# Residual split of the expert input tiles in the scatter phase moved from GpSimd to VectorE, with the one-hot batch loop regrouped by token block

A Trainium2 kernel in raw Bass, reviewed for correctness before it was run.

## The reference

~~~python
import math
import jax, jax.numpy as jnp
from jax import lax
import numpy as np
D_MODEL = 1024
BATCH = 1
SEQ = 512
DEPTH = 1
CHUNK = 64
D_MIX = D_MODEL
D_POOL = D_MIX // 2
D_LRU = D_MIX - D_POOL
POOL_WINDOWS = (2, 4, 8, 16)
POOL_GROUPS = len(POOL_WINDOWS)
POOL_GW = D_POOL // POOL_GROUPS
LRU_HEADS = 8
LRU_HD = D_LRU // LRU_HEADS
CONV_W = 4
LRU_C = 8.0
PEER_HEADS = 8
PEER_NKEYS = 128
PEER_N = PEER_NKEYS * PEER_NKEYS
PEER_DKEY = 256
PEER_TOPK = 16
PEER_BLOCK = 128
LN_EPS = 1e-5
ALPHA = (2.0 * DEPTH) ** 0.25
BETA = (8.0 * DEPTH) ** -0.25
kernel_name = "hybrid_pool_rglru_peer_deepnorm_adaln"
def layer_norm(x, g, b):
    xf = x.astype(jnp.float32)
    mu = jnp.mean(xf, axis=-1, keepdims=True)
    var = jnp.mean(jnp.square(xf - mu), axis=-1, keepdims=True)
    y = (xf - mu) * lax.rsqrt(var + LN_EPS)
    return (y * g.astype(jnp.float32) + b.astype(jnp.float32)).astype(x.dtype)
def pool_mixer(p, w_grp, scale):
    B, S, _ = p.shape
    pf = p.astype(jnp.float32).reshape(B, S, POOL_GROUPS, POOL_GW)
    cs = jnp.cumsum(pf, axis=1)
    count = jnp.arange(1, S + 1, dtype=jnp.float32)
    outs = []
    for g, w in enumerate(POOL_WINDOWS):
        cg = cs[:, :, g]
        lag = jnp.pad(cg[:, :S - w], ((0, 0), (w, 0), (0, 0)))
        mean = (cg - lag) / jnp.minimum(count, float(w))[None, :, None]
        outs.append(mean - pf[:, :, g])
    y = jnp.stack(outs, axis=2).astype(p.dtype)
    y = jnp.einsum('bsgi,gij->bsgj', y, w_grp).reshape(B, S, D_POOL)
    return y * scale
def _lin_rec_combine(left, right):
    a1, b1 = left
    a2, b2 = right
    return a1 * a2, a2 * b1 + b2
def rglru_mixer(xr, yg, conv_w, conv_b, wa, ba, wx, bx, lam):
    B, S, _ = xr.shape
    xc = lax.conv_general_dilated(xr, conv_w, window_strides=(1,), padding=((CONV_W - 1, 0),),
                                  dimension_numbers=('NWC', 'WIO', 'NWC'),
                                  feature_group_count=D_LRU) + conv_b
    xh = xc.reshape(B, S, LRU_HEADS, LRU_HD)
    r = jax.nn.sigmoid(jnp.einsum('bshi,hij->bshj', xh, wa) + ba).reshape(B, S, D_LRU)
    i = jax.nn.sigmoid(jnp.einsum('bshi,hij->bshj', xh, wx) + bx).reshape(B, S, D_LRU)
    log_a = -LRU_C * jax.nn.softplus(-lam.astype(jnp.float32)) * r.astype(jnp.float32)
    a = jnp.exp(log_a)
    b = jnp.sqrt(-jnp.expm1(2.0 * log_a)) * (i * xc).astype(jnp.float32)
    _, h = lax.associative_scan(_lin_rec_combine, (a, b), axis=1)
    return h.astype(xr.dtype) * jax.nn.gelu(yg)
def peer(h, w_q, k1, k2, u, v):
    B, S, D = h.shape
    T = B * S
    half = PEER_DKEY // 2
    hf = h.reshape(T, D)
    q = (hf @ w_q).reshape(T, PEER_HEADS, PEER_DKEY).astype(jnp.float32)
    q = (q - jnp.mean(q, -1, keepdims=True)) * lax.rsqrt(jnp.var(q, -1, keepdims=True) + LN_EPS)
    s1 = jnp.einsum('thd,nd->thn', q[..., :half], k1.astype(jnp.float32))
    s2 = jnp.einsum('thd,nd->thn', q[..., half:], k2.astype(jnp.float32))
    v1, i1 = lax.top_k(s1, PEER_TOPK)
    v2, i2 = lax.top_k(s2, PEER_TOPK)
    cand = (v1[..., :, None] + v2[..., None, :]).reshape(T, PEER_HEADS, PEER_TOPK * PEER_TOPK)
    vs, j = lax.top_k(cand, PEER_TOPK)
    e = (jnp.take_along_axis(i1, j // PEER_TOPK, axis=-1) * PEER_NKEYS
         + jnp.take_along_axis(i2, j % PEER_TOPK, axis=-1))
    g = jax.nn.softmax(vs, axis=-1).astype(h.dtype)
    nb = T // PEER_BLOCK
    hk = PEER_HEADS * PEER_TOPK
    xb_all = hf.reshape(nb, PEER_BLOCK, D)
    eb_all = e.reshape(nb, PEER_BLOCK, hk)
    gb_all = g.reshape(nb, PEER_BLOCK, hk)
    def block(args):
        xb, eb, gb = args
        act = jax.nn.gelu(jnp.einsum('td,tkd->tk', xb, u[eb]))
        return jnp.einsum('tk,tkd->td', gb * act, v[eb])
    out = lax.map(block, (xb_all, eb_all, gb_all))
    return out.reshape(B, S, D)
def setup_inputs(seed: int = 0) -> dict:
    key = jax.random.key(seed)
    ks = jax.random.split(key, 32)
    f32 = jnp.float32
    D = D_MODEL
    L = DEPTH
    def nrm(k, shape, s):
        return jax.random.normal(k, shape, f32) * s
    gate_slots = jnp.repeat(jnp.array([0.0, 0.0, 1.0, 0.0, 0.0, 1.0], f32), D)
    a_c = jax.random.uniform(ks[15], (L, D_LRU), f32, 0.9, 0.999)
    a0 = a_c ** (1.0 / LRU_C)
    return {
        "x": nrm(ks[0], (BATCH, SEQ, D), 1.0),
        "c": nrm(ks[1], (BATCH, D), 1.0),
        "ln0_g": 1.0 + nrm(ks[2], (D,), 0.02),
        "ln0_b": nrm(ks[3], (D,), 0.02),
        "ada_w": nrm(ks[4], (L, D, 6 * D), 0.2 * D ** -0.5),
        "ada_b": gate_slots + nrm(ks[5], (L, 6 * D), 0.02),
        "w_in": nrm(ks[6], (L, D, D_POOL + 2 * D_LRU), D ** -0.5),
        "pool_w": nrm(ks[7], (L, POOL_GROUPS, POOL_GW, POOL_GW), POOL_GW ** -0.5),
        "pool_scale": 1.0 + nrm(ks[8], (L, D_POOL), 0.02),
        "conv_w": nrm(ks[9], (L, CONV_W, 1, D_LRU), CONV_W ** -0.5),
        "conv_b": nrm(ks[10], (L, D_LRU), 0.02),
        "lru_wa": nrm(ks[11], (L, LRU_HEADS, LRU_HD, LRU_HD), LRU_HD ** -0.5),
        "lru_ba": nrm(ks[12], (L, LRU_HEADS, LRU_HD), 0.02),
        "lru_wx": nrm(ks[13], (L, LRU_HEADS, LRU_HD, LRU_HD), LRU_HD ** -0.5),
        "lru_bx": nrm(ks[14], (L, LRU_HEADS, LRU_HD), 0.02),
        "lru_lambda": jnp.log(a0) - jnp.log1p(-a0),
        "w_out": nrm(ks[16], (L, D_MIX, D), BETA * D_MIX ** -0.5),
        "ln1_g": 1.0 + nrm(ks[17], (L, D), 0.02),
        "ln1_b": nrm(ks[18], (L, D), 0.02),
        "peer_wq": nrm(ks[19], (L, D, PEER_HEADS * PEER_DKEY), D ** -0.5),
        "peer_k1": nrm(ks[20], (L, PEER_NKEYS, PEER_DKEY // 2), (PEER_DKEY // 2) ** -0.5),
        "peer_k2": nrm(ks[21], (L, PEER_NKEYS, PEER_DKEY // 2), (PEER_DKEY // 2) ** -0.5),
        "peer_u": nrm(ks[22], (L, PEER_N, D), D ** -0.5),
        "peer_v": nrm(ks[23], (L, PEER_N, D), BETA),
        "ln2_g": 1.0 + nrm(ks[24], (L, D), 0.02),
        "ln2_b": nrm(ks[25], (L, D), 0.02),
    }
def reference(x, c, ln0_g, ln0_b, ada_w, ada_b, w_in, pool_w, pool_scale, conv_w, conv_b,
              lru_wa, lru_ba, lru_wx, lru_bx, lru_lambda, w_out, ln1_g, ln1_b,
              peer_wq, peer_k1, peer_k2, peer_u, peer_v, ln2_g, ln2_b):
    x = layer_norm(x, ln0_g, ln0_b)
    cond = jax.nn.silu(c)
    for l in range(DEPTH):
        mod = cond @ ada_w[l] + ada_b[l]
        sh1, sc1, g1, sh2, sc2, g2 = [m[:, None, :] for m in jnp.split(mod, 6, axis=-1)]
        h = x * (1.0 + sc1) + sh1
        z = h @ w_in[l]
        zp = z[..., :D_POOL]
        zx = z[..., D_POOL:D_POOL + D_LRU]
        zg = z[..., D_POOL + D_LRU:]
        y_pool = pool_mixer(zp, pool_w[l], pool_scale[l])
        y_lru = rglru_mixer(zx, zg, conv_w[l], conv_b[l], lru_wa[l], lru_ba[l],
                            lru_wx[l], lru_bx[l], lru_lambda[l])
        y = jnp.concatenate([y_pool, y_lru], axis=-1) @ w_out[l]
        x = layer_norm(ALPHA * x + g1 * y, ln1_g[l], ln1_b[l])
        h = x * (1.0 + sc2) + sh2
        y = peer(h, peer_wq[l], peer_k1[l], peer_k2[l], peer_u[l], peer_v[l])
        x = layer_norm(ALPHA * x + g2 * y, ln2_g[l], ln2_b[l])
    return x
_drawn_inputs = setup_inputs
def setup_inputs(seed=0):
    import zlib
    import numpy as np
    out = dict(_drawn_inputs(seed))
    spreads = {}
    factors = {'lru_ba': 19.445, 'lru_bx': 5.725, 'ln2_g': 8.167, 'ln2_b': 8.021, 'pool_scale': 2.791}
    for name, (base, spread) in spreads.items():
        noise = np.random.default_rng([zlib.crc32(name.encode()), seed]).standard_normal(out[name].shape)
        drawn = base * np.exp(spread * noise) if base else spread * noise
        out[name] = __import__('jax').numpy.asarray(drawn.astype(out[name].dtype))
    for name, factor in factors.items():
        out[name] = (out[name] * factor).astype(out[name].dtype)
    return out
~~~

## The kernel before

This version passed the check below.

Parts that the change does not touch are left out, as marked.

~~~python
from contextlib import ExitStack
import concourse.bass as bass
from concourse import mybir
from concourse.alu_op_type import AluOpType as ALU
F32 = mybir.dt.float32
F32R = mybir.dt.float32r
F16 = mybir.dt.float16
U32 = mybir.dt.uint32
ACT = mybir.ActivationFunctionType
AX = mybir.AxisListType
P = 128
D = 1024
KD = D // P
S = 512
TB = S // P
NMOD = 6
WINDOWS = (2, 4, 8, 16)
NG = len(WINDOWS)
CONV_W = 4
H = 8
DK = 256
NK = 128
K = 16
PICKS = H * K
CHUNK_C = 512
PIECES = ([("ada", j) for j in range(4)] + [("win", 1), ("ada", 4), ("ada", 5), ("win", 0), ("ada", 6), ("ada", 7)]
          + [("win", 2), ("ada", 8), ("ada", 9), ("wout", 0), ("wout", 1), ("ada", 10)]
          + [("wq", 0), ("ada", 11), ("wq", 1), ("wq", 2), ("wq", 3)])
GATE_PIECES = (4, 5, 10, 11)
SLOTS = 4
SLOT_OF = [n % SLOTS for n in range(len(PIECES) - 5)] + [0, 3, 1, 2, 3]
CAND_A = 4 * K
CAND = CAND_A + (K - 4) * 4
LN_EPS = 1e-5
ALPHA = 2.0 ** 0.25
LRU_C = 8.0
DROPPED = -3.0e38
PAD_P = max(WINDOWS)
PAD_C = 4
NT = NK
GT = 2
RT = 2 * GT
OUTS = 2 * TB
TOK = 2
PAIRS = 4
BATCH = PAIRS * TOK
BUFS = 4
STAGE_T = 64
NST = S // STAGE_T
T_TURN, T_RANK, T_SCATTER, T_STORE = 22, 24, 4 * TB, 8
T_EARLY = T_RANK + T_SCATTER + T_STORE
GATE_UP = 2.0 ** 15
COLS = {}
# ... lines 54 to 59 left out
NCOLS = _n
ROWS = ("ln0_g", "ln0_b", "ln1_g", "ln1_b", "ln2_g", "ln2_b", "gate1_b", "gate2_b")
FIN_POOL = 3
BANKS_X = (2, 3, 4, 5)
BANKS_H = (4, 5, 0, 1)
NZ = 12
Y_BANKS = 6
BANKS_RANK = (7, 1)
BANKS_SCATTER = (7, 6)
AT_SCORES = (6, 12)
AT_EXP = 20
C_ID, C_IOTA, C_ONE, C_MEAN, C_EPS, C_CNT = 0, P, 2 * P, 3 * P, 3 * P + 1, 3 * P + 2
NCONST = C_CNT + NG * PAD_P
# ... lines 73 to 79 left out
def build(nc, x, cols, rows, consts, ada_w, w_in, w_out, wq, pool_w, wa, wx, k1t, k2t, ut, v, out):
    ctx = ExitStack()
    with ctx:
        def sb(name, shape, dt=F32):
            return ctx.enter_context(nc.sbuf_tensor(name, shape, dt))
        def sem(name):
            return ctx.enter_context(nc.semaphore(name))
        gates = nc.dram_tensor("gates_dram", [NT // 2, P, NST, 2 * STAGE_T], F32, kind="Internal").ap()
        early = nc.dram_tensor("early_dram", [T_EARLY, P, S], F32, kind="Internal").ap()
        bank = [ctx.enter_context(nc.psum_tensor(f"bank{i}", [P, 512], F32)) for i in range(8)]
# ... lines 90 to 107 left out
        ARENA = 23552
        wbuf = before.enter_context(nc.sbuf_tensor("wbuf", [P, SLOTS * KD * CHUNK_C], F32))
        arena = before.enter_context(nc.sbuf_tensor("arena", [P, ARENA], F32))
        before.close()
        u_raw = sb("u_raw", [P, RT, KD, P])
        v_raw = sb("v_raw", [P, RT, D])
        early_in = sb("early_in", [P, RT, S])
# ... lines 115 to 118 left out
        w_full = sb("w_full", [P, GT, S])
        u_hi, u_lo = (sb(n, [P, GT, KD, P], F32R) for n in ("u_hi", "u_lo"))
        h_lo = sb("h_lo", [P, KD, S], F32R)
        gelu_out = sb("gelu_out", [P, GT, S])
# ... lines 123 to 153 left out
        AFTER_Z = (8192 + 5120)
# ... lines 155 to 166 left out
        key_of = tail[:, :key_words].bitcast(F16).rearrange("p (i t) -> p i t", t=TOK)
        hot_at = ([tail[:, key_words + n * hot_words:key_words + (n + 1) * hot_words] for n in range(BUFS)]
                  + [acc[:, n, :] for n in range(BUFS)])
        hot = [a.bitcast(F16).rearrange("p (n q i t) -> p n q i t", n=2, q=PAIRS, t=TOK) for a in hot_at]
        onehot = hot[:2] + hot[BUFS:BUFS + 2]
        gate = hot[2:BUFS] + hot[BUFS + 2:]
        wT = tail[:, key_words + BUFS * hot_words:key_words + BUFS * hot_words + S]
        iT, wThl = (arena[:, a:a + S].bitcast(F16).rearrange("p (b n t) -> p b n t", n=2, t=BATCH)
                    for a in (ARENA - 2 * S, ARENA - S))
        i1T, i2T, wTh, wTl = iT[:, :, 0], iT[:, :, 1], wThl[:, :, 0], wThl[:, :, 1]
        s_x = [sem(f"x_landed{n}") for n in range(TB)]
        s_piece = [sem(f"piece_landed{n}") for n in range(SLOTS)]
# ... lines 179 to 197 left out
        (s_hmean, s_centre, s_qmm, s_qev, s_smm, s_sev, s_routed, s_e1e2, s_qsd,
         s_shift, s_exp, s_wt, s_hot, s_scmm, s_scev) = (
            sem(n) for n in (
                "head_mean_ready", "wq_centred", "q_summed", "q_ready", "scores_summed", "scores_ready",
                "scores_ranked", "experts_ready",
                "q_sd_ready", "values_shifted", "exp_ready", "weights_ready",
                "onehots_ready", "scatter_bank_full", "scatter_bank_read"))
        s_hhi, s_hlo, s_uhi, s_ulo, s_vhi, s_vlo, s_whi, s_wlo, s_keyof = (
            sem(n) for n in ("h_hi_ready", "h_lo_ready", "u_hi_ready", "u_lo_ready", "v_hi_ready", "v_lo_ready",
                             "weighted_hi_ready", "weighted_lo_ready", "key_table_ready"))
# ... lines 208 to 212 left out
        s_wthi, s_wtlo = sem("weights_hi_ready"), sem("weights_lo_ready")
        s_onehot = sem("index_onehots_ready")
        s_cv, s_cl, s_cs, s_cf, s_ff = (sem(n) for n in ("vector_step", "route_step", "softmax_step",
                                                   "final_step", "final_stats"))
# ... lines 217 to 234 left out
        def weights(n):
# ... lines 236 to 239 left out
            return piece("wq", h // 2)[:, :, at:at + P]
        def of_batch(tables, n):
            return (tables[:, bass.ds(n, 1)].rearrange("p b n (q t) -> p (b n) q t", q=PAIRS).unsqueeze(3)
                    .to_broadcast([P, 2, PAIRS, P, TOK]))
        block = ctx.enter_context(nc.Block())
        @block.sync
        def _(sp):
# ... lines 247 to 255 left out
            def load_u(i, c):
                tile = i * RT + (c + RT)
                sp.wait_ge(s_ulo, i * RT + (c + 1))
                sp.dma_start(u_raw[:, c % RT:c % RT + 1], ut[bass.ds(tile, 1)]
                             .rearrange("a p k n -> p a k n")).then_inc(s_u[c % RT], 16)
            def store_early(i, c):
# ... lines 262 to 266 left out
            for s in range(RT):
                sp.dma_start(u_raw[:, s], ut[s]).then_inc(s_u[s], 16)
            with sp.Fori(0, T_RANK // RT) as i:
                for s in range(RT):
                    load_u(i, s)
                    store_early(i, s)
            with sp.Fori(0, TB) as i:
                for s in range(RT):
                    load_u(i, T_RANK + s)
                    if s % 2:
                        block_of = i * 2 + s // 2
                        sp.wait_ge(s_scev, i * (P // 4) + (4 + (s // 2 + 1) * STAGE_T // 4))
                        sp.dma_start(gates[:, :, bass.ds(block_of, 1), :].rearrange("g p a n -> p g a n"),
                                     stage[s // 2].rearrange("p (g j a) t -> p g a (j t)", j=2, a=1)
                                     ).then_inc(s_stage[s // 2], 16)
                    store_early(i, T_RANK + s)
            sp.wait_ge(s_stage[0], 16 * (TB + 1))
            for s in range(2):
                sp.dma_start(v_raw[:, s, :], v[s]).then_inc(s_v[s], 16)
            for s in range(T_STORE):
                load_u(0, T_RANK + T_SCATTER + s)
                store_early(0, T_RANK + T_SCATTER + s)
                if s < RT:
                    sp.dma_start(early_in[:, s, :], early[s]).then_inc(s_early[s], 16)
# ... lines 291 to 299 left out
            def load(i, with_u, with_early):
                for s in range(RT):
# ... lines 302 to 313 left out
                    if s % 2:
                        g = s // 2
                        sp.dma_start(gate_in[:, g:g + 1].rearrange("p a b j t -> p a (b j t)"),
                                     gates[bass.ds(pair, 1)].rearrange("a p b n -> p a (b n)")
                                     ).then_inc(s_g[g], 16)
            with sp.Fori(0, T_EARLY // RT - 1) as i:
                load(i, False, True)
            load(T_EARLY // RT - 1, False, False)
            with sp.Fori(T_EARLY // RT, NT // RT - 1) as i:
                load(i, True, False)
            for tb in range(TB):
# ... lines 325 to 328 left out
        def _(pool):
# ... lines 330 to 351 left out
                else:
                    pool.wait_ge(s_x0mul, TB * nth + tb + 1)
                    pool.tensor_tensor(xt[:, tb, :], xt[:, tb, :], row_b[:, :], ALU.add).then_inc(s_x0, 1)
            pool.wait_ge(s_piece[3], 16)
            load_rows("ln0_g", "ln0_b")
            load_gate_bias("gate1_b")
            def lo_weights(n):
                pool.wait_ge(s_wthi, n + 1)
                pool.tensor_tensor(u_lo[:, n % 2], weights(n), u_hi[:, n % 2].bitcast(F32), ALU.subtract
                                   ).then_inc(s_wtlo, 1)
            lo_weights(0)
            lo_weights(1)
            for n in range(2 * TB):
                affine(0, n)
                lo_weights(n + 2)
            for n in range(2 * TB + 2, NZ):
                lo_weights(n)
            pool.wait_ge(s_x0, TB)
            load_rows("ln1_g", "ln1_b")
            pool.wait_ge(s_sig, 8)
            for c in range(4):
                pool.tensor_tensor(gi[:, c, :], gi[:, c, :], xc[:, c, :], ALU.mult).then_inc(s_ix, 1)
            def centre(h):
                pool.wait_ge(s_hmean, h + 1)
                w = piece("wq", h // 2)[:, :, (h % 2) * DK:(h % 2 + 1) * DK]
                pool.tensor_tensor(w, w, hmean[:, h, :].unsqueeze(2).to_broadcast([P, KD, DK]), ALU.add
                                   ).then_inc(s_centre, 1)
            centre(0)
            pool.wait_ge(s_ymm, 2 * TB)
            pool.wait_ge(s_yres, 2 * TB)
            load_gate_bias("gate2_b")
            pool.dma_start(keys[:, 0, :], k1t).then_inc(s_keys, 16)
            pool.dma_start(keys[:, 1, :], k2t).then_inc(s_keys, 16)
            lo_weights(NZ)
            lo_weights(NZ + 1)
            for h in range(1, H):
                centre(h)
                lo_weights(NZ + 2 * h)
                lo_weights(NZ + 2 * h + 1)
            def split_u(i, c):
                pool.wait_ge(s_uhi, i * RT + (c + 1))
                pool.tensor_tensor(u_lo[:, c % GT], u_raw[:, c % RT], u_hi[:, c % GT].bitcast(F32), ALU.subtract
                                   ).then_inc(s_ulo, 1)
            def split_v(s, n):
                pool.wait_ge(s_vhi, n + 1)
                pool.tensor_tensor(v_lo[:, s, :], v_raw[:, s, :], v_hi[:, s, :].bitcast(F32), ALU.subtract
                                   ).then_inc(s_vlo, 1)
            split_u(0, 0)
            split_u(0, 1)
            pool.wait_ge(s_wtlo, NZ + 2 * H)
            for n in range(2 * TB):
                split_u(0, GT + n)
                affine(1, n)
            pool.wait_ge(s_x0, 2 * TB)
            load_rows("ln2_g", "ln2_b")
            with pool.Fori(2 * TB // RT, T_RANK // RT - 1) as i:
                for s in range(RT):
                    split_u(i, GT + s)
            for n in range(T_RANK - RT, T_RANK - 1):
                split_u(0, GT + n)
            with pool.Fori(0, TB) as i:
                for step in range(RT):
                    split_u(i, T_RANK + GT - 1 + step)
            pool.wait_ge(s_scmm, 4 + S // 4)
            pool.memset(acc[:, :, :], 0.0).then_inc(s_zacc, 1)
            for n in range(T_EARLY - T_STORE - 1, T_EARLY):
                if n == T_EARLY - GT:
                    for s in range(GT):
                        split_v(s, s)
                split_u(0, GT + n)
            with pool.Fori(0, NT // RT - 1) as i:
                for c in range(GT, GT + RT):
                    split_v(c % RT, i * RT + c)
            for n in range(NT - GT, NT):
                split_v(n % RT, n)
            pool.wait_ge(s_rows, 96)
            for tb in range(FIN_POOL):
                pool.wait_ge(s_fnorm, tb + 1)
                pool.tensor_tensor(xt[:, tb, :], xt[:, tb, :], row_g[:, :], ALU.mult).then_inc(s_fing, 1)
                pool.wait_ge(s_fing, tb + 1)
                pool.tensor_tensor(xt[:, tb, :], xt[:, tb, :], row_b[:, :], ALU.add).then_inc(s_fin[tb], 1)
        @block.scalar
        def _(act):
            act.dma_start(col[:, :], cols).then_inc(s_col, 16)
            act.dma_start(cst[:, :], consts).then_inc(s_cst, 16)
            act.wait_ge(s_col, 16)
            act.wait_ge(s_cst, 16)
            act.activation(silu_c, vec("c"), ACT.Silu).then_inc(s_silu, 1)
            act.wait_ge(s_absl, 1)
            act.activation(t4[2], t4[0], ACT.Exp, scale=-1.0).then_inc(s_expl, 1)
            def root_of_variance(nth):
                for tb in range(TB):
                    act.wait_ge(s_aggr, TB * nth + tb + 1)
                    act.activation(sd[:, tb:tb + 1], mv[:, tb, 1:2], ACT.Sqrt, bias=eps).then_inc(s_sd, 1)
            def modulate(nth, banks, scale, bias):
                act.wait_ge(s_sc, nth + 1)
                for k in range(KD):
                    act.wait_ge(s_tr, KD * nth + k + 1)
                    act.activation(h_hi[:, k, :], bank[banks[k % len(banks)]][:, :], ACT.Identity,
                                   bias=bias[:, k:k + 1], scale=scale[:, k:k + 1]).then_inc(s_hhi, 1)
            def hi_weights(n):
                if n < NZ:
                    wait_piece(act, "win", win_order[n // 4])
                    if n >= 2:
                        act.wait_ge(s_zmm, n - 1)
                else:
                    m = n - NZ
                    act.wait_ge(s_centre, m // 2 + 1)
                    if m >= 2:
                        act.wait_ge(s_qmm, m - 1)
                act.activation(u_hi[:, n % 2], weights(n), ACT.Copy).then_inc(s_wthi, 1)
            root_of_variance(0)
            hi_weights(0)
            modulate(0, BANKS_X, scale1, bias1)
            hi_weights(1)
            act.wait_ge(s_zero, 4)
            for n in range(12):
                dst = (zx[:, n % 4, PAD_C:], zp[:, n % 4, PAD_P:], zg[:, n % 4, :])[n // 4]
                act.wait_ge(s_zmm, n + 1)
                act.activation(dst, bank[n % 2][:, :], ACT.Copy).then_inc(s_zev, 1)
                if n + 2 < NZ:
                    hi_weights(n + 2)
            act.wait_ge(s_zev, 12)
# ... lines 475 to 516 left out
            def hi_u(i, c):
                act.wait_ge(s_u[c % RT], i * 16 + 16 * (c // RT + 1))
                if c >= GT or not isinstance(i, int):
                    act.wait_ge(s_amm, i * RT + (c - (GT - 1)))
                act.activation(u_hi[:, c % GT], u_raw[:, c % RT], ACT.Copy).then_inc(s_uhi, 1)
            def early_gelu(i, c, banks):
                act.wait_ge(s_amm, i * RT + (c + 1))
# ... lines 524 to 551 left out
            for n, (dst, scale) in enumerate(((i1T, 1.0), (i2T, 1.0), (wT[:, 0:S // 2], GATE_UP),
                                              (wT[:, S // 2:], GATE_UP))):
                act.wait_ge(s_scmm, n + 1)
                src_at = slice(0, S) if n < 2 else slice((n - 2) * S // 2, (n - 1) * S // 2)
                made = bank[n][:, src_at]
                if n < 2:
                    made = made.rearrange("p (b t) -> p b t", t=BATCH)
                act.activation(dst, made, ACT.Copy, scale=scale).then_inc(s_scev, 1)
            for n in range(T_TURN, T_RANK):
                early_gelu(0, n, BANKS_SCATTER)
            with act.Fori(0, TB) as i:
                for s in range(RT):
                    b = s // 2
                    if s % 2 == 0:
                        act.wait_ge(s_stage[b], i * 16 + 16)
                    for q in range(8):
                        act.wait_ge(s_scmm, i * (P // 4) + (4 + s * 8 + q + 1))
                        at = (s % 2) * 32 + 4 * q
                        dst = stage[b][:, :, at:at + 4].rearrange("p i t -> p t i")
                        act.activation(dst, bank[q % 4][:, :].rearrange("p (t i) -> p t i", t=4), ACT.Copy,
                                       scale=1.0 / GATE_UP).then_inc(s_scev, 1)
                    early_gelu(i, T_RANK + s, BANKS_SCATTER)
            def hi_v(s, landed, free):
                act.wait_ge(s_v[s], landed)
# ... lines 576 to 578 left out
            for n in range(T_STORE):
                early_gelu(0, T_RANK + T_SCATTER + n, BANKS_SCATTER)
                if n == T_STORE - 3:
                    act.wait_ge(s_stage[1], 16 * (TB + 1))
# ... lines 583 to 605 left out
            group(0, 1, False, False, False, False)
            with act.Fori(1, T_EARLY // RT - 1) as i:
                group(i, 0, False, False, False, False)
                group(i, 1, False, False, False, False)
            group(T_EARLY // RT - 1, 0, False, False, False, False)
            group(T_EARLY // RT - 1, 1, False, True, True, False)
            with act.Fori(T_EARLY // RT, NT // RT - 1) as i:
                group(i, 0, False, True, True, False)
                group(i, 1, False, True, True, False)
# ... lines 615 to 622 left out
        def _(pe):
# ... lines 624 to 652 left out
            for n in range(12):
# ... lines 654 to 656 left out
                for k in range(KD):
                    if n == 0:
                        pe.wait_ge(s_hlo, k + 1)
                    mm = thrice(bank[n % 2][:, :], k, KD, ((u_hi[:, n % 2, k, :], u_lo[:, n % 2, k, :]),
                                                           (h_hi[:, k, :], h_lo[:, k, :])))
                mm.then_inc(s_zmm, 1)
# ... lines 663 to 701 left out
            def queries(par, h, first):
                for half in range(2):
# ... lines 704 to 706 left out
                    for k in range(KD):
                        if first:
                            pe.wait_ge(s_hlo, KD + k + 1)
                        mm = thrice(bank[half][:, :], k, KD, ((u_hi[:, half, k, :], u_lo[:, half, k, :]),
                                                              (h_hi[:, k, :], h_lo[:, k, :])))
                    mm.then_inc(s_qmm, 1)
# ... lines 713 to 744 left out
            def expert_inputs(i, c, b, free, chunks=range(KD)):
                if 0 in chunks:
                    pe.wait_ge(s_ulo, i * RT + (c + 1))
                    if free is not None:
                        pe.wait_ge(s_act, free)
                for k in chunks:
                    mm = thrice(bank[b][:, :], k, KD, ((u_hi[:, c % GT, k, :], u_lo[:, c % GT, k, :]),
                                                       (h_hi[:, k, :], h_lo[:, k, :])))
                if KD - 1 in chunks:
                    mm.then_inc(s_amm, 1)
            pe.wait_ge(s_qev, 2 * H)
            for c in range(RT):
                if c == GT:
                    scores(1, H - 1, False, static_at(H - 1))
                expert_inputs(0, c, BANKS_RANK[c % GT], c - (GT - 1) if c >= GT else None)
            with pe.Fori(1, T_TURN // RT) as i:
                for c in range(RT):
                    expert_inputs(i, c, BANKS_RANK[c % GT], i * RT + (c - (GT - 1)))
# ... lines 763 to 767 left out
            for n, (m, blocks) in enumerate(((e1, range(TB)), (e2, range(TB)), (wt, range(TB // 2)),
# ... lines 769 to 771 left out
                for tb in blocks:
                    mm = pe.transpose(bank[n][:, tb * P:(tb + 1) * P], m[:, tb, :], ident)
                mm.then_inc(s_scmm, 1)
            def scatter(i, step):
                for q in range(4):
                    n, b = step * 2 + q // 2, (step * 2 + q // 2) % BUFS
                    pe.wait_ge(s_hot, i * (P // BATCH) + (n + 1))
                    pe.wait_ge(s_scev, i * (P // 4) + (step * 4 + q + 1))
                    for t in range(4):
                        pair, at = divmod(4 * (q % 2) + t, TOK)
                        pe.matmul(bank[q][:, t * P:(t + 1) * P], onehot[b][:, 1, pair, :, at],
                                  gate[b][:, 0, pair, :, at], start=True, stop=False)
                        mm = pe.matmul(bank[q][:, t * P:(t + 1) * P], onehot[b][:, 1, pair, :, at],
                                       gate[b][:, 1, pair, :, at], start=False, stop=True)
                    mm.then_inc(s_scmm, 1)
            for c in range(T_TURN, T_RANK):
                expert_inputs(0, c, BANKS_SCATTER[c % GT], c - (GT - 1))
            with pe.Fori(0, TB) as i:
                for step in range(2 * RT):
                    scatter(i, step)
                    c = T_RANK + step // 2
                    expert_inputs(i, c, BANKS_SCATTER[c % GT], i * RT + (c - (GT - 1)),
                                  range((step % 2) * KD // 2, (step % 2 + 1) * KD // 2))
            for c in range(T_RANK + T_SCATTER, T_EARLY):
                expert_inputs(0, c, BANKS_SCATTER[c % GT], c - (GT - 1))
            def values(o, n, first, slots, j0=0, total=GT):
# ... lines 798 to 819 left out
            group(0, 1, False, False)
            with pe.Fori(1, T_EARLY // RT - 1) as i:
                group(i, 0, False, False)
                group(i, 1, False, False)
            group(T_EARLY // RT - 1, 0, False, False)
            pe.wait_ge(s_scev, 4 + S // 4)
            group(T_EARLY // RT - 1, 1, False, True)
            with pe.Fori(T_EARLY // RT, NT // RT - 1) as i:
                group(i, 0, False, True)
                group(i, 1, False, True)
# ... lines 830 to 843 left out
        def _(ve):
# ... lines 845 to 851 left out
            def normalise(nth, tb):
# ... lines 853 to 855 left out
                ve.tensor_scalar(xt[:, tb, :], xt[:, tb, :], mv[:, tb, 0:1], rstd[:, tb:tb + 1],
                                 ALU.subtract, ALU.mult).then_inc(s_ln, 1)
            def partial_modulation(j):
                n = ada_order.index(j)
# ... lines 860 to 889 left out
            def low_input(nth, banks, scale, bias):
                ve.wait_ge(s_part, len(ada_order) if nth else 4)
                ve.wait_ge(s_sc, nth + 1)
                for k in range(KD):
# ... lines 894 to 896 left out
                    ve.wait_ge(s_h, KD * nth + k + 1)
                    ve.tensor_tensor(h_lo[:, k, :], hT[:, k, :], h_hi[:, k, :].bitcast(F32), ALU.subtract
                                     ).then_inc(s_hlo, 1)
            ve.wait_ge(s_col, 16)
# ... lines 901 to 956 left out
            for g, w in enumerate(WINDOWS):
                b = bufs[g + 1][:, g, PAD_P:]
                last = ve.scalar_tensor_tensor(out=b, in0=b, scalar=1.0 / w, in1=zp[:, g, PAD_P:],
                                               op0=ALU.mult, op1=ALU.subtract)
            link(last)
            for g in range(NG):
                ve.tensor_tensor(bufs[g + 1][:, g, PAD_P:2 * PAD_P], ramp[:, g, :], zp[:, g, PAD_P:2 * PAD_P],
                                 ALU.subtract).then_inc(s_pooly, 1)
            partial_modulation(8)
            partial_modulation(9)
# ... lines 967 to 1023 left out
            normalise(1, TB - 1)
            def top_k(parts, step, done=None):
                for val, idx, data in parts:
                    last = ve.max(val[:, 0:8], data)
                step(last)
                for val, idx, data in parts:
                    ve.max_index(idx[:, 0:8], val[:, 0:8], data)
                for val, idx, data in parts:
                    last = ve.match_replace(data, val[:, 0:8], data, DROPPED)
                step(last)
                for val, idx, data in parts:
                    last = ve.max(val[:, 8:16], data)
                step(last)
                for val, idx, data in parts:
                    last = ve.max_index(idx[:, 8:16], val[:, 8:16], data)
# ... lines 1039 to 1043 left out
            def route(par, h, chain):
                def step(ins):
                    chain.link(ins)
                    ve.sem_inc(s_turn, 1)
                ve.wait_ge(s_sev, h * 2 + 2)
                ve.sem_inc(s_turn, 1)
                last = top_k([(s_val[:, half, tb, :], s_pos[:, half, tb, :].bitcast(U32),
                               s_all[:, par, tb, half * NK:(half + 1) * NK])
                              for tb in range(TB) for half in range(2)], step)
                last.then_inc(s_routed, 1)
                ve.wait_ge(s_routed, h + 1)
                ve.tensor_copy(s_posf, s_pos.bitcast(U32))
                ve.tensor_tensor(cand[:, :, 0:CAND_A].rearrange("p t (a b) -> p t a b", a=4),
                                 s_val[:, 0, :, 0:4].unsqueeze(3).to_broadcast([P, TB, 4, K]),
                                 s_val[:, 1, :, :].unsqueeze(2).to_broadcast([P, TB, 4, K]), ALU.add)
                step(ve.tensor_tensor(cand[:, :, CAND_A:].rearrange("p t (a b) -> p t a b", a=K - 4),
                                      s_val[:, 0, :, 4:].unsqueeze(3).to_broadcast([P, TB, K - 4, 4]),
                                      s_val[:, 1, :, 0:4].unsqueeze(2).to_broadcast([P, TB, K - 4, 4]), ALU.add))
                step(top_k([(c_val[:, tb, :], c_idx[:, tb, :].bitcast(U32), cand[:, tb, :]) for tb in range(TB)], step))
                ve.tensor_copy(vs[:, :, bass.ds(h * K, K)], c_val)
                ve.tensor_scalar(dci[0], ci, 2, None, ALU.logical_shift_right)
                ve.tensor_scalar(dci[1], ci, 4, None, ALU.logical_shift_right)
                ve.tensor_scalar(dci[2], ci, 12, None, ALU.bitwise_and)
                step(ve.tensor_scalar(dci[3], ci, 3, None, ALU.bitwise_and))
                ve.scalar_tensor_tensor(out=ka, in0=dci[0], scalar=-12.0, in1=dci[1], op0=ALU.add, op1=ALU.max)
                step(ve.scalar_tensor_tensor(out=low, in0=ci, scalar=float(CAND_A), in1=dci[2],
                                             op0=ALU.is_lt, op1=ALU.mult))
                step(ve.tensor_tensor(kb, low, dci[3], ALU.add))
                ve.tensor_tensor(eq_b, kb.unsqueeze(2).to_broadcast([P, TB * K, K]), iota16, ALU.is_equal)
                step(ve.tensor_tensor(eq_a, ka.unsqueeze(2).to_broadcast([P, TB * K, K]), iota16, ALU.is_equal))
                ea = eq_a.rearrange("p (t j) a -> p t j a", t=TB)
                eb = eq_b.rearrange("p (t j) a -> p t j a", t=TB)
                ve.tensor_tensor(ea, ea, s_posf[:, 0].unsqueeze(2).to_broadcast([P, TB, K, K]), ALU.mult)
                step(ve.tensor_tensor(eb, eb, s_posf[:, 1].unsqueeze(2).to_broadcast([P, TB, K, K]), ALU.mult))
                ve.tensor_reduce(e1[:, :, bass.ds(h * K, K)], ea, AX.X, ALU.add)
                ve.tensor_reduce(e2[:, :, bass.ds(h * K, K)], eb, AX.X, ALU.add).then_inc(s_e1e2, 1)
            low_input(1, BANKS_H, scale2, bias2)
            add_gate_row(1)
            for j in range(1, 4):
                wait_piece(ve, "wq", j)
                link(head_means(j))
                scaled_means(j)
            with ve.Fori(0, H // 2) as i:
                chain = Chain(ve, s_cl, i, 2 * STEPS_ROUTE)
                route(0, i * 2, chain)
                route(1, i * 2 + 1, chain)
                assert chain.n == 2 * STEPS_ROUTE, chain.n
            link = Chain(ve, s_cs).link
            ve.wait_ge(s_qsd, 1)
            link(ve.reciprocal(pk[:, 1, :], pk[:, 0, :]))
            v4 = vs.rearrange("p t (h k) -> p t h k", h=H)
            w4 = wt.rearrange("p t (h k) -> p t h k", h=H)
            full = [P, TB, H, K]
            link(ve.tensor_tensor(v4, v4, pk[:, 1, :].rearrange("p (h t) -> p t h", h=H).unsqueeze(3).to_broadcast(full),
                                  ALU.mult))
            ve.tensor_tensor(w4, v4, v4[:, :, :, 0:1].to_broadcast(full), ALU.subtract).then_inc(s_shift, 1)
            ve.tensor_copy(key_of, iota.unsqueeze(2).to_broadcast([P, P, TOK]))
            ve.wait_ge(s_exp, 1)
            link(ve.tensor_reduce(pk[:, 2, :].rearrange("p (t h) -> p t h", t=TB), v4, AX.X, ALU.add))
            link(ve.reciprocal(pk[:, 3, :], pk[:, 2, :]))
            ve.tensor_tensor(w4, v4, pk[:, 3, :].rearrange("p (t h) -> p t h", t=TB).unsqueeze(3).to_broadcast(full),
                             ALU.mult).then_inc(s_wt, 1)
            ve.wait_ge(s_scev, 4)
            for b in range(2):
                ve.sem_inc(s_stage[b], 16)
            wT_b = wT.rearrange("p (b t) -> p b t", t=BATCH)
            ve.tensor_copy(wTh, wT_b).then_inc(s_keyof, 1)
            ve.wait_ge(s_keyof, 1)
            ve.tensor_tensor(wTl, wT_b, wTh, ALU.subtract).then_inc(s_keyof, 1)
            ve.wait_ge(s_keyof, 2)
            both = [P, 2, PAIRS, P, TOK]
            def index_onehots(i, m):
                if m >= BUFS or not isinstance(i, int):
                    ve.wait_ge(s_scmm, i * (2 * BUFS) + (4 + 2 * (m - BUFS + 1)))
                ve.tensor_tensor(onehot[m % BUFS], key_of.unsqueeze(1).unsqueeze(1).to_broadcast(both),
                                 of_batch(iT, i * BUFS + m), ALU.is_equal).then_inc(s_onehot, 1)
            def gate_onehots(i, m):
                ve.wait_ge(s_onehot, i * BUFS + (m + 1))
                ve.tensor_tensor(gate[m % BUFS], onehot[m % BUFS][:, 0:1].to_broadcast(both),
                                 of_batch(wThl, i * BUFS + m), ALU.mult).then_inc(s_hot, 1)
            def batches(i):
                for m in range(0, BUFS, 2):
                    index_onehots(i, m)
                    index_onehots(i, m + 1)
                    gate_onehots(i, m)
                    gate_onehots(i, m + 1)
            batches(0)
            with ve.Fori(1, S // (BUFS * BATCH)) as i:
                batches(i)
            def split_u(i, c):
                ve.wait_ge(s_uhi, i * RT + (c + 1))
                ve.tensor_tensor(u_lo[:, c % GT], u_raw[:, c % RT], u_hi[:, c % GT].bitcast(F32), ALU.subtract
                                 ).then_inc(s_ulo, 1)
            def weigh(i, c, is_early, free):
                s, j, n = c % RT, c % GT, i * RT + c
                if is_early:
                    ve.wait_ge(s_early[s], i * 16 + 16 * (c // RT + 1))
                else:
                    ve.wait_ge(s_act, n + 1)
                g = c // GT
                ve.wait_ge(s_g[g % 2], i * 16 + 16 * (g // 2 + 1))
                made = (early_in[:, s, :] if is_early else gelu_out[:, j, :])
                ve.tensor_tensor(w_full[:, j, :].rearrange("p (b t) -> p b t", b=NST),
                                 made.rearrange("p (b t) -> p b t", b=NST), gate_in[:, g % 2, :, j, :], ALU.mult
                                 ).then_inc(s_w, 1)
                if free is not None:
                    ve.wait_ge(s_vmm, free)
                ve.wait_ge(s_w, n + 1)
                ve.tensor_copy(w_hi[:, s, :], w_full[:, j, :]).then_inc(s_whi, 1)
                ve.wait_ge(s_whi, n + 1)
                ve.tensor_tensor(w_lo[:, s, :], w_full[:, j, :], w_hi[:, s, :].bitcast(F32), ALU.subtract
                                 ).then_inc(s_wlo, 1)
            def add_up(o, n):
                ve.wait_ge(s_vmm, n + 1)
                part = acc[:, o // 2, (o % 2) * 512:(o % 2 + 1) * 512]
                ve.tensor_tensor(part, part, bank[4 + o % 4][:, :], ALU.add).then_inc(s_acc, 1)
            def group(i, g2, first, is_early, ahead, last):
                g = i * 2 + g2
                if not first:
                    ve.wait_ge(s_acc, g * OUTS)
                for j in range(GT):
                    if not last:
                        c = (g2 + 1) * GT + j
                        weigh(i, c, is_early, None if first else g * OUTS)
                        if ahead:
                            split_u(i, c + GT)
                    for o in range(j * OUTS // GT, (j + 1) * OUTS // GT):
                        add_up(o, g * OUTS + o)
            ve.wait_ge(s_scmm, 4 + S // 4)
            for j in range(GT):
                weigh(0, j, True, None)
            ve.wait_ge(s_zacc, 1)
            ve.wait_ge(s_ulo, T_EARLY + GT)
            group(0, 0, True, True, False, False)
            group(0, 1, False, True, False, False)
            with ve.Fori(1, T_EARLY // RT - 1) as i:
                group(i, 0, False, True, False, False)
                group(i, 1, False, True, False, False)
            group(T_EARLY // RT - 1, 0, False, True, False, False)
            group(T_EARLY // RT - 1, 1, False, False, True, False)
            with ve.Fori(T_EARLY // RT, NT // RT - 1) as i:
                group(i, 0, False, False, True, False)
                group(i, 1, False, False, True, False)
            last_sum = (NT // GT - 2) * OUTS
            ve.wait_ge(s_acc, last_sum)
            ve.wait_ge(s_rowg, 4)
            ve.wait_ge(s_x0, 2 * TB)
            ve.wait_ge(s_rows, 96)
            link = Chain(ve, s_cf).link
            for tb in range(TB):
                last = ve.tensor_tensor(acc[:, tb, :], acc[:, tb, :], row_gate[:, :], ALU.mult)
            link(last)
            for tb in range(TB):
# ... lines 1197 to 1226 left out
STEPS_ROUTE = 13
def constants():
    import numpy as np
    a = np.zeros((P, NCONST), np.float32)
    a[:, C_ID:C_ID + P] = np.eye(P)
# ... lines 1232 to 1239 left out
def kernel(x, c, ln0_g, ln0_b, ada_w, ada_b, w_in, pool_w, pool_scale, conv_w, conv_b,
           lru_wa, lru_ba, lru_wx, lru_bx, lru_lambda, w_out, ln1_g, ln1_b,
           peer_wq, peer_k1, peer_k2, peer_u, peer_v, ln2_g, ln2_b):
    import numpy as np
    import concourse.bacc as bacc
    from concourse.bass_utils import run_bass_kernel_spmd
    def chunks(a):
# ... lines 1247 to 1264 left out
    ins = {n: nc.dram_tensor(n + "_dram", a.shape, F32, kind="ExternalInput").ap() for n, a in arrays.items()}
    out = nc.dram_tensor("out_dram", (S, D), F32, kind="ExternalOutput").ap()
# ... lines 1267 to 1271 left out
~~~

## The change

During the scatter phase the low part `u_lo` of sixteen expert tiles is now computed by VectorE, between its one-hot batches, and no longer by the slower GpSimd loop. The batch loop is regrouped so that one trip covers a token block of 16 batches. Four tile splits are spread through each trip, one after every fourth batch. GpSimd keeps the tiles before and after this phase, and the tile numbering and semaphore counts stay continuous.

~~~diff
--- before.py
+++ after.py
@@ -408,11 +408,8 @@
                 for s in range(RT):
                     split_u(i, GT + s)
             for n in range(T_RANK - RT, T_RANK - 1):
                 split_u(0, GT + n)
-            with pool.Fori(0, TB) as i:
-                for step in range(RT):
-                    split_u(i, T_RANK + GT - 1 + step)
             pool.wait_ge(s_scmm, 4 + S // 4)
             pool.memset(acc[:, :, :], 0.0).then_inc(s_zacc, 1)
             for n in range(T_EARLY - T_STORE - 1, T_EARLY):
                 if n == T_EARLY - GT:
@@ -1111,30 +1108,32 @@
             ve.wait_ge(s_keyof, 1)
             ve.tensor_tensor(wTl, wT_b, wTh, ALU.subtract).then_inc(s_keyof, 1)
             ve.wait_ge(s_keyof, 2)
             both = [P, 2, PAIRS, P, TOK]
+            def split_u(i, c):
+                ve.wait_ge(s_uhi, i * RT + (c + 1))
+                ve.tensor_tensor(u_lo[:, c % GT], u_raw[:, c % RT], u_hi[:, c % GT].bitcast(F32), ALU.subtract
+                                 ).then_inc(s_ulo, 1)
             def index_onehots(i, m):
                 if m >= BUFS or not isinstance(i, int):
-                    ve.wait_ge(s_scmm, i * (2 * BUFS) + (4 + 2 * (m - BUFS + 1)))
+                    ve.wait_ge(s_scmm, i * (P // 4) + (4 + 2 * (m - BUFS + 1)))
                 ve.tensor_tensor(onehot[m % BUFS], key_of.unsqueeze(1).unsqueeze(1).to_broadcast(both),
-                                 of_batch(iT, i * BUFS + m), ALU.is_equal).then_inc(s_onehot, 1)
+                                 of_batch(iT, i * (P // BATCH) + m), ALU.is_equal).then_inc(s_onehot, 1)
             def gate_onehots(i, m):
-                ve.wait_ge(s_onehot, i * BUFS + (m + 1))
+                ve.wait_ge(s_onehot, i * (P // BATCH) + (m + 1))
                 ve.tensor_tensor(gate[m % BUFS], onehot[m % BUFS][:, 0:1].to_broadcast(both),
-                                 of_batch(wThl, i * BUFS + m), ALU.mult).then_inc(s_hot, 1)
+                                 of_batch(wThl, i * (P // BATCH) + m), ALU.mult).then_inc(s_hot, 1)
             def batches(i):
-                for m in range(0, BUFS, 2):
+                for m in range(0, P // BATCH, 2):
                     index_onehots(i, m)
                     index_onehots(i, m + 1)
                     gate_onehots(i, m)
                     gate_onehots(i, m + 1)
+                    if m % BUFS == BUFS - 2:
+                        split_u(i, T_RANK + GT - 1 + m // BUFS)
             batches(0)
-            with ve.Fori(1, S // (BUFS * BATCH)) as i:
+            with ve.Fori(1, TB) as i:
                 batches(i)
-            def split_u(i, c):
-                ve.wait_ge(s_uhi, i * RT + (c + 1))
-                ve.tensor_tensor(u_lo[:, c % GT], u_raw[:, c % RT], u_hi[:, c % GT].bitcast(F32), ALU.subtract
-                                 ).then_inc(s_ulo, 1)
             def weigh(i, c, is_early, free):
                 s, j, n = c % RT, c % GT, i * RT + c
                 if is_early:
                     ve.wait_ge(s_early[s], i * 16 + 16 * (c // RT + 1))
~~~

## The check

The check is the build for the chip, then a run in the instruction-level simulator with its race detector on. The run must end, and the outputs must be finite and agree with the reference within bounds. The ways it can end:

A. it passes
B. a data race: two accesses to the same memory (SBUF, PSUM or DRAM) that nothing orders, a PSUM bank conflict among them
C. a semaphore race: a wait that different increments can meet, or an increment or clear that is not ordered with a wait and can change what the wait sees
D. deadlock or hang: instructions wait on each other for ever, whether the build finds the cycle, the simulator stops, or the run times out
E. NaN or inf turns up in an output or on the way
F. wrong values: finite, but they differ from the reference by more than the check allows
G. a read of memory that was never written or still holds another tile's data, or an access out of bounds
H. the build refuses the kernel: no space, an operand or instruction that the hardware rules do not allow, or a check of the builder such as low-precision accumulation
I. the chip stops the program with an error

## The review, before the run

**Tile coverage.** GpSimd's static loop `for n in range(T_RANK - RT, T_RANK - 1)` ends with tile 24. VectorE takes `T_RANK + GT - 1 + m // BUFS` with `i * RT` added, which is tiles 25 to 40. GpSimd resumes with `split_u(0, GT + n)` from n = 39, which is tile 41. Each tile is split once, and the total reaches 50 for `ve.wait_ge(s_ulo, T_EARLY + GT)`. The slots `c % RT` and `c % GT` stay right because `i * RT` is a multiple of both.

**Batch counts.** `P // BATCH` is 16, and four trips give 64 batches. A batch adds two to `s_scmm`, so a trip adds 32 = `P // 4`. For i = 1, m = 0 the wait is 32 + 4 - 6 = 30, which is batch 12 consumed. That is the previous user of buffer 0. The `s_onehot` and `of_batch` indices use the same 16 per trip. Safe.

**Deadlock.** Split 25 needs `s_uhi` 26, hence `s_amm` 24, which PE reaches before the scatter loop. Split 26 follows batches 6 and 7 and needs tile 24 done. PE finishes tile 24 in step 1, from batches 0 to 3. Step 2 needs batches 4 and 5, which come before split 26. The pattern holds for splits 27 and 28 and in later trips. SP's loads and stage stores wait on values that are reached in the same order. No cycle was found.

**`u_lo` and `u_raw` reuse.** Split c waits for `s_uhi` c + 1. ScalarE's `hi_u` waits for `s_amm` c - 1 before that, so PE has finished tile c - 2 in the same slot. The write-after-read is ordered.

**`acc` reuse.** GpSimd's memset waits for `s_scmm` 132, so all one-hots there have been consumed.

**Operand legality and numerics.** The same `split_u` already ran on VectorE later in the kernel. Only the engine changes.

**`s_ulo` now has two writers that hand over twice.** This is the place that deserves the least trust. Consumers use exact counts: PE has `pe.wait_ge(s_ulo, i * RT + (c + 1))`, and SP's `load_u` has the same form. A count proves a particular tile only if the increments come in tile order.

At the first handover, GpSimd's split of tile 24 should take the count from 24 to 25. VectorE's split of tile 25 waits only for `s_uhi` 26. Tracing that back, `hi_u(25)` waits for `s_amm` 24, so tile 23 is summed, and PE waited only for `s_ulo` 24 to do it. The other VectorE waits between its `s_wt` increment and that split are `s_scev` 4, `s_keyof` and `s_onehot`. The first four batches carry no `s_scmm` wait. None of these includes GpSimd's completion of tile 24.

VectorE's increment can therefore be the one that brings `s_ulo` to 25. PE could then read `u_lo[:, 0]` for tile 24 while GpSimd is still writing it. SP could overwrite `u_raw[:, 0]` with tile 28 under GpSimd's read.

The return handover has the same gap. VectorE's split of tile 40 follows its last `s_hot`, so GpSimd's `s_scmm` 132 does not cover it. GpSimd's split of tile 41 needs `s_uhi` 42, hence `s_amm` 40, hence only `s_ulo` 40. PE's wait for 41 can then be met by GpSimd's increment for tile 41.

The old handover at tile 50 closed this with `ve.wait_ge(s_ulo, T_EARLY + GT)`. Neither new handover has such a wait. Typical timing probably keeps the order, since VectorE builds four batches first and a tile is many matmuls. Values would then likely be right, but a detector that asks for ordering should object to the semaphore. The same gap could instead be reported as a data race on `u_lo` or `u_raw`.

**Chances.** A 13%, B 11%, C 70%, D 2%, E 0.5%, F 1.5%, G 0.5%, H 1%, I 0.5%.

Forecast: C

## The result

The version failed with a semaphore race.

~~~text
SemaphoreRace: DVE (I-5643) increments semaphore 184:u_lo_ready from 25 to 26 and is not ordered after PE (I-3144)'s wait for it >= 25, which can be met by Pool (I-679) (incremented it to 25) and also by this update: on hardware the wait may pass after either.
~~~

## The repair

A later version passed the same check. Against the failing version:

~~~diff
--- before.py
+++ after.py
@@ -404,18 +404,19 @@
                 affine(1, n)
             pool.wait_ge(s_x0, 2 * TB)
             load_rows("ln2_g", "ln2_b")
             with pool.Fori(2 * TB // RT, T_RANK // RT - 1) as i:
                 for s in range(RT):
                     split_u(i, GT + s)
             for n in range(T_RANK - RT, T_RANK - 1):
                 split_u(0, GT + n)
             pool.wait_ge(s_scmm, 4 + S // 4)
+            pool.wait_ge(s_ulo, T_RANK + T_SCATTER + 1)
             pool.memset(acc[:, :, :], 0.0).then_inc(s_zacc, 1)
             for n in range(T_EARLY - T_STORE - 1, T_EARLY):
                 if n == T_EARLY - GT:
                     for s in range(GT):
                         split_v(s, s)
                 split_u(0, GT + n)
             with pool.Fori(0, NT // RT - 1) as i:
                 for c in range(GT, GT + RT):
                     split_v(c % RT, i * RT + c)
@@ -1124,18 +1125,19 @@
                                  of_batch(wThl, i * (P // BATCH) + m), ALU.mult).then_inc(s_hot, 1)
             def batches(i):
                 for m in range(0, P // BATCH, 2):
                     index_onehots(i, m)
                     index_onehots(i, m + 1)
                     gate_onehots(i, m)
                     gate_onehots(i, m + 1)
                     if m % BUFS == BUFS - 2:
                         split_u(i, T_RANK + GT - 1 + m // BUFS)
+            ve.wait_ge(s_ulo, T_RANK + 1)
             batches(0)
             with ve.Fori(1, TB) as i:
                 batches(i)
             def weigh(i, c, is_early, free):
                 s, j, n = c % RT, c % GT, i * RT + c
                 if is_early:
                     ve.wait_ge(s_early[s], i * 16 + 16 * (c // RT + 1))
                 else:
                     ve.wait_ge(s_act, n + 1)
~~~

## Which parts matter

Each of these was run through the same check:

- only the part of the repair at lines 413 to 413 (from `pool.memset(acc[:, :, :], 0.0).then_inc(s_zacc, 1)`) of the failing version: failed with a semaphore race, as before
- only the part of the repair at lines 1133 to 1133 (from `batches(0)`) of the failing version: failed with a semaphore race ("SemaphoreRace: Pool (I-683) increments semaphore 184:u_lo_ready from 41 to 42 and is not ordered after PE (I-3623)'s wait for it >= 41, which can be met by DVE (I-6075) (incremented it to 41) and also by this update: on hardware the wait may pass after either.")

## Why

Every split of an expert input tile adds one to `s_ulo`, and the consumers wait for exact counts. PE waits with `pe.wait_ge(s_ulo, i * RT + (c + 1))`, and SP's `load_u` waits with the same form. A count of c + 1 proves that tile c is split only if the increments arrive in tile order. While one engine does all the splits, its program order gives that. The change gives tiles 25 to 40 to VectorE and leaves the tiles up to 24 and from 41 to 49 on GpSimd, so the writer changes at tile 25 and again at tile 41, ahead of the old change at tile 50.

**First handover.** GpSimd's loop `for n in range(T_RANK - RT, T_RANK - 1)` has n = 20, 21, 22 and splits tiles 22, 23 and 24. Tile 24 takes the count from 24 to 25. VectorE's first split is at m = 2 of `batches(0)`, with c = `T_RANK + GT - 1` = 25, and should take it from 25 to 26.

VectorE waits there for `s_uhi` 26. ScalarE's `hi_u` for tile 25 waits for `s_amm` 24, which says that PE has summed tile 23. PE needed only `s_ulo` 24 for that. Nothing in the chain includes GpSimd's increment for tile 24, so VectorE's increment may be the one that makes 25.

PE's wait for 25 belongs to tile 24, in step 0 of the first trip of its scatter loop (i = 0, c = 24). Either update can meet it, which is the tool's message: the DVE increment "from 25 to 26" is "not ordered after PE (I-3144)'s wait for it >= 25", which Pool or DVE can satisfy.

**Second handover.** VectorE's last split is tile 40 (i = 3, m = 14) and brings the count to 41. GpSimd resumes at n = 39 with tile 41. Its wait for `s_scmm` 132 follows from VectorE's last one-hots, and those come before split 40 in VectorE's order. Its `s_uhi` 42 implies `s_amm` 40, and so only `s_ulo` 40. GpSimd can thus raise the count to 41 ahead of VectorE.

**The repair.** `ve.wait_ge(s_ulo, T_RANK + 1)` waits for 25, so GpSimd's tile 24 is finished before any VectorE increment. `pool.wait_ge(s_ulo, T_RANK + T_SCATTER + 1)` waits for 41, so VectorE's tile 40 is finished before GpSimd adds again. With both, the increments come in tile order on every schedule. This cures the fault and does not merely quiet the checker.

The runs of parts show that both lines are needed. With only the GpSimd wait, the check fails as before. With only the VectorE wait, the first race is gone and the tool reports the second: Pool "from 41 to 42" against PE's wait for 41, which is PE's wait for tile 40.

The regrouping of the batch loop (`P // BATCH`, `P // 4`, `ve.Fori(1, TB)`) has no part in the fault. The repair keeps it unchanged and the check passes.

The evidence does not settle how often the order is really inverted. It also does not show whether the GpSimd wait has to stand before the `memset`, or whether the VectorE wait could stand later, just before split 25 (not run). SP's waits in `load_u` have the same weakness; the tool printed only PE's.

## On a chip

It could do harm on a chip, since a count does not say which engine raised it: PE could read `u_lo[:, 0]` for tile 24 while GpSimd still writes it, and SP could load tile 28 over the raw tile that GpSimd still reads. This rests on the code; the Trainium skill's page "DMA: Bandwidth & Descriptors" reports the same arithmetic measured with two DMAs that share a semaphore, where a wait passed early and stale data was read. For that GpSimd would have to lag by at least about a tile of PE work, and no chip run is shown.

## The review in hindsight

The review was right, on both the letter and the cause. The deciding step was "A count proves a particular tile only if the increments come in tile order", followed by tracing split 25 back through `s_uhi` 26 and `s_amm` 24 to `s_ulo` 24. That named the very wait for 25 which the tool printed.

It then found the return handover at tile 41 with the same method. The run with only the VectorE wait confirmed it, with the counts 41 and 42. The remark that the old handover at tile 50 was closed by `ve.wait_ge(s_ulo, T_EARLY + GT)` pointed at the form of the repair.

The closing of the batch counts and of deadlock also held, since the repaired version keeps those lines and passes.

## What to carry to other kernels

When work that increments one semaphore moves from one engine to another, check every handover, the return included, and not only that the totals still agree. Trace what the new writer's first increment waits for. If that chain does not include the old writer's last increment, a consumer's exact count can be met by the wrong update. A wait by the new writer for the old writer's final count, placed before the new writer's first increment at each handover, orders those increments; the other accesses that the change moves still need their own check.
